# A change to a kernel

A Trainium2 kernel in raw Bass. Each change is traced through the code before it is run; then its result is given, and at the end why.

## The inputs

From the reference program:

~~~python
D_MODEL = 2048
BATCH = 1
SEQ = 256
DEPTH = 1
GLA_HEADS = 4
GLA_DK = 256
GLA_DV = 512
GLA_GATE_RANK = 16
GLA_GATE_TEMP = 16.0
GLA_CHUNK = 64
DSA_HEADS = 16
DSA_HEAD_DIM = 128
IDX_HEADS = 16
IDX_DIM = 64
DSA_TOPK = 256
DSA_QBLOCK = 128
MEM_LEN = 256
XATTN_HEADS = 4
XATTN_HEAD_DIM = D_MODEL // XATTN_HEADS
PEER_HEADS = 8
PEER_NKEYS = 128
PEER_NEXPERTS = PEER_NKEYS * PEER_NKEYS
PEER_KEY_DIM = 256
PEER_HALF = PEER_KEY_DIM // 2
PEER_TOPK = 16
PEER_BLOCK = 64
ROPE_THETA = 10000.0
RMS_EPS = 1e-6
IN_WIDTHS = (
    GLA_HEADS * GLA_DK,
    GLA_HEADS * GLA_DK,
    GLA_HEADS * GLA_DV,
    GLA_HEADS * GLA_DV,
    GLA_GATE_RANK,
    DSA_HEADS * DSA_HEAD_DIM,
    DSA_HEAD_DIM,
    DSA_HEAD_DIM,
    IDX_HEADS * IDX_DIM,
    IDX_DIM,
    IDX_HEADS,
    D_MODEL,
    D_MODEL,
)
IN_DIM = sum(IN_WIDTHS)
kernel_name = "hybrid_gla_dsa_peer_block"
_drawn_inputs = setup_inputs
def setup_inputs(seed: int = 0) -> dict:
    key = jax.random.key(seed)
    ks = jax.random.split(key, 24)
    f32 = jnp.float32
    D = D_MODEL
    L = DEPTH
    def nrm(k, shape, scale):
        return jax.random.normal(k, shape, f32) * scale
    def gain(k, shape):
        return 1.0 + 0.02 * jax.random.normal(k, shape, f32)
    return {
        "x": nrm(ks[0], (BATCH, SEQ, D), 1.0),
        "mem": nrm(ks[1], (BATCH, MEM_LEN, D), 1.0),
        "positions": jnp.broadcast_to(jnp.arange(SEQ, dtype=jnp.int32), (BATCH, SEQ)),
        "norm_mix_g": gain(ks[2], (L, D)),
        "w_in": nrm(ks[3], (L, D, IN_DIM), D ** -0.5),
        "gla_gate_w2": nrm(ks[4], (L, GLA_GATE_RANK, GLA_HEADS * GLA_DK), GLA_GATE_RANK ** -0.5),
        "gla_gate_b": nrm(ks[5], (L, GLA_HEADS * GLA_DK), 0.1),
        "gla_head_norm_g": gain(ks[6], (L, GLA_HEADS, GLA_DV)),
        "w_proj_gla": nrm(ks[7], (L, GLA_HEADS * GLA_DV, D), (GLA_HEADS * GLA_DV) ** -0.5),
        "w_proj_dsa": nrm(ks[8], (L, DSA_HEADS * DSA_HEAD_DIM, D), (DSA_HEADS * DSA_HEAD_DIM) ** -0.5),
        "w_out": nrm(ks[9], (L, D, D), D ** -0.5),
        "norm_x_g": gain(ks[10], (L, D)),
        "norm_mem_g": gain(ks[11], (L, D)),
        "w_xq": nrm(ks[12], (L, D, XATTN_HEADS * XATTN_HEAD_DIM), D ** -0.5),
        "w_xk": nrm(ks[13], (L, D, XATTN_HEADS * XATTN_HEAD_DIM), D ** -0.5),
        "w_xv": nrm(ks[14], (L, D, XATTN_HEADS * XATTN_HEAD_DIM), D ** -0.5),
        "w_xo": nrm(ks[15], (L, XATTN_HEADS * XATTN_HEAD_DIM, D), (XATTN_HEADS * XATTN_HEAD_DIM) ** -0.5),
        "norm_ffn_g": gain(ks[16], (L, D)),
        "peer_wq": nrm(ks[17], (L, D, PEER_HEADS * PEER_KEY_DIM), D ** -0.5),
        "peer_sub_keys": nrm(ks[18], (L, PEER_HEADS, 2, PEER_NKEYS, PEER_HALF), PEER_HALF ** -0.5),
        "peer_u": nrm(ks[19], (L, PEER_NEXPERTS, D), D ** -0.5),
        "peer_v": nrm(ks[20], (L, PEER_NEXPERTS, D), 0.5),
        "norm_final_g": gain(ks[21], (D,)),
    }
def setup_inputs(seed=0):
    import zlib
    import numpy as np
    out = dict(_drawn_inputs(seed))
    spreads = {}
    factors = {'gla_head_norm_g': 2.787,
     'norm_x_g': 4.819,
     'norm_mem_g': 3.886,
     'norm_final_g': 7.622,
     'norm_ffn_g': 5.867}
    for name, (base, spread) in spreads.items():
        noise = np.random.default_rng([zlib.crc32(name.encode()), seed]).standard_normal(out[name].shape)
        drawn = base * np.exp(spread * noise) if base else spread * noise
        out[name] = jnp.asarray(drawn.astype(out[name].dtype))
    for name, factor in factors.items():
        out[name] = (out[name] * factor).astype(out[name].dtype)
    return out
~~~

## The kernel

This version passes the check below. Parts that the changes do not touch are left out, as marked.

~~~python
from contextlib import ExitStack, contextmanager
import numpy as np
import concourse.bass as bass
from concourse import mybir
F32 = mybir.dt.float32
F32R = mybir.dt.float32r
I32 = mybir.dt.int32
U32 = mybir.dt.uint32
ALU = mybir.AluOpType
ACT = mybir.ActivationFunctionType
AX = mybir.AxisListType
P = 128
T = 256
TT = T // P
D = 2048
KT = D // P
CH = 256
UQ = 4
UK = KT // UQ
EPS = 1e-6
GLA_H, DK, DV, RANK = 4, 256, 512, 16
# ... lines 22 to 25 left out
PEER_H, NKEYS, PTOP = 8, 128, 16
# ... lines 27 to 38 left out
UNIT = 4
UNITS = T // UNIT
# ... lines 41 to 59 left out
GA = GL + 12
XK = GA + 8
WO = XK + 4
XV = WO + 4
XQ = XV + 4
XO = XQ + 4
# ... lines 66 to 68 left out
C_IDENT = 0
# ... lines 70 to 99 left out
        self.eng, self.sem, self.apart, self.base, self.n = eng, sem, apart, 0, 0
# ... lines 101 to 104 left out
        for ins in steps:
# ... lines 106 to 117 left out
class Apart:
    def __init__(self, eng, met):
        self.eng, self.met, self.value = eng, met, eng.alloc_register("wait_value")
    def __call__(self, sem, value):
        if isinstance(value, int):
            wait(self.eng, sem, value)
# ... lines 124 to 127 left out
def wait(eng, sem, value):
    if not isinstance(value, int) or value > 0:
        eng.wait_ge(sem, value)
def hybrid_block(nc, a):
    ctx = ExitStack()
    sems = {}
    def sem(name):
        if name not in sems:
            sems[name] = ctx.enter_context(nc.semaphore(name))
        return sems[name]
    base = (nc.sbuf_base + 63) // 64 * 64
    K = 1024
    def sb(name, shape, at, dt=F32):
        return nc.alloc_sbuf_tensor_at("b_" + name, [P] + list(shape), dt, offset=base + int(at))[:]
    RAW, HI, LO, ACTV, ATTN, HT, SCR, MRG, WRK, SML = (0, 32 * K, 48 * K, 64 * K, 96 * K, 128 * K, 144 * K, 160 * K,
                                                       176 * K, 192 * K)
    raw = sb("raw", [2 * UQ, UK, CH], RAW)
    w_hi = sb("w_hi", [UQ, UK, CH], HI, F32R)
# ... lines 146 to 151 stand in the diff
    scr = sb("scr", [KT, T], SCR)
    merged = sb("merged", [KT, T], MRG)
    xN = sb("xN", [TT, D], MRG)
    kcT = sb("kcT", [KT, T], MRG)
    vcN = sb("vcN", [TT, D], WRK)
    memN = sb("memN", [TT, D], SCR)
    memT = sb("memT", [KT, T], WRK)
    SMALLW = 3 * P + IDX_H + RANK
    ROWS = DH + IDX_H + RANK
    small_w = sb("small_w", [KT, SMALLW], ATTN)
# ... lines 162 to 256 left out
    assert base + s2 + 608 <= nc.sbuf_usable_end
    ident = consts[:, C_IDENT:C_IDENT + P]
    def const(n):
        return consts[:, n:n + 1]
    def mask(n):
# ... lines 262 to 267 stand in the diff
    units_used = sem("units_used")
    bank_free = [sem(f"bank_free{c}") for c in range(2)]
    def unit(p, c, q=0):
        return 8 * p + 4 * c + q
    def halves(x, m):
        return x.rearrange("p a (n s m) -> p (a n) s m", s=2, m=m)
    def load_pair(sp, apart, p, sources):
        for c, (w, col) in enumerate(sources):
            rows = w.rearrange("(q k p) n -> q p k n", q=UQ, p=P)
            for q in range(UQ):
                apart(w_split, unit(p, c, q) - 2 * UQ + 1)
                sp.dma_start(raw[:, UQ * c + q], rows[q][:, :, bass.ds(col, CH)]).then_inc(w_landed[UQ * c + q], 16)
    def split_high(act, p, c, quarters=range(UQ)):
        for q in quarters:
            act.wait_ge(w_landed[UQ * c + q], p * 16 + 16)
            wait(act, units_used, unit(p, c, q) - UQ + 1)
            act.activation(w_hi[:, q], raw[:, UQ * c + q], ACT.Copy).then_inc(w_high, 1)
    def split_low(dve, p, c, quarters=range(UQ)):
        for q in quarters:
            dve.wait_ge(w_high, unit(p, c, q) + 1)
            dve.tensor_tensor(w_lo[:, q], raw[:, UQ * c + q], w_hi[:, q].bitcast(F32), ALU.subtract).then_inc(w_split, 1)
    def multiply(pe, p, c, hi, lo, tokens_out=False, operand=None, behind=None):
        wait(pe, bank_free[c], p)
        for q in range(UQ):
            pe.wait_ge(w_split, unit(p, c, q) + 1)
            if operand is not None:
                operand_ready(pe, operand, q + 1)
            for n in range(2):
                for k in range(UK):
                    kt = UK * q + k
                    for t, (x, w) in enumerate(((hi, w_hi), (lo, w_hi), (hi, w_lo))):
                        if tokens_out:
                            lhs, rhs = x[:, kt, n * P:(n + 1) * P], w[:, q, k, :]
                        else:
                            lhs, rhs = w[:, q, k, n * P:(n + 1) * P], x[:, kt, :]
                        mm = pe.matmul(proj[c][:, n], lhs, rhs, start=(q == 0 and n == 0 and k == 0 and t == 0),
                                       stop=(q == UQ - 1 and k == UK - 1 and t == 2), skip_group_check=True)
# ... lines 305 to 310 stand in the diff
        split(eng, p, 1)
        evac(p, 0)
        if not last:
            split(eng, p + 1, 0)
        evac(p, 1)
    def nothing(p, c):
# ... lines 317 to 323 left out
    def squares(eng, tag, src, quarters, on_activation=True):
        for q in quarters:
            k = slice(4 * q, 4 * q + 4)
# ... lines 327 to 330 left out
    def sum_tiles(dve, tag):
# ... lines 332 to 335 left out
        dve.tensor_reduce(rstd, scr.rearrange("p k t -> p t k"), AX.X, ALU.add).then_inc(sem("tile_sums"), 1)
# ... lines 337 to 342 left out
    def norm_scale(dve, link, tag, src, row, quarters=range(4)):
# ... lines 344 to 353 left out
    def operand_high(act, tag, src, hi):
        for q in range(4):
            if tag in NORMS:
                normed(act, tag, q + 1)
            act.activation(hi[:, 4 * q:4 * q + 4], src[:, 4 * q:4 * q + 4], ACT.Copy).then_inc(sem("operand_high"), 1)
# ... lines 359 to 361 left out
    def operand_low(eng, tag, src, hi, lo, pool=False, quarters=range(4)):
# ... lines 363 to 368 left out
    def residual_high(act, i):
        act.wait_ge(bank_free[1], XO + i + 1)
# ... lines 371 to 385 left out
    def turn_in(pe, tag, src, steps=range(8)):
        before = nth(TURNED, tag, 8)
        for j in steps:
            wait(pe, sem("copied_in"), before + j - 3 if j > 3 else 0)
            for k in range(2):
                for t in range(TT):
                    mm = pe.transpose(bank[2 + j % 4][:, k * T + t * P:k * T + (t + 1) * P],
                                      src[:, t, (2 * j + k) * P:(2 * j + k + 1) * P], ident)
            mm.then_inc(sem("turned_in"), 1)
    def copy_in(act, tag, dst, steps=range(8)):
        before = nth(TURNED, tag, 8)
        for j in steps:
            act.wait_ge(sem("turned_in"), before + j + 1)
            act.activation(dst[:, 2 * j:2 * j + 2], bank[2 + j % 4].rearrange("p (k t) -> p k t", k=2),
                           ACT.Copy).then_inc(sem("copied_in"), 1)
# ... lines 401 to 407 left out
    def col_at(u):
        first = UNITS // 2
# ... lines 410 to 451 left out
    def over(eng, lo, hi, body):
        if hi - lo == 1:
            body(lo)
        else:
            with eng.Fori(lo, hi) as i:
                body(i)
# ... lines 458 to 474 left out
        for dst, name, w in ((0, "i_k", IDX_D), (IDX_D, "i_k", IDX_D), (P, "d_k", DH), (2 * P, "d_v", DH), (3 * P, "i_w", IDX_H),
                             (3 * P + IDX_H, "g_low", RANK)):
# ... lines 477 to 480 left out
        def stream(first, lo, hi, w, col=0):
# ... lines 482 to 494 left out
        for first, name in ((XK, "w_xk"), (WO, "w_out"), (XV, "w_xv"), (XQ, "w_xq"), (XO, "w_xo"), (PQ, "peer_wq")):
# ... lines 496 to 517 left out
    def _(pool):
        apart = Apart(pool, sem("keep_ready"))
        def drop_hidden(out, in_, fill, done):
            pool.affine_select(out=out[:, 0:P], in_=in_[:, 0:P], compare_op=ALU.is_ge, fill=fill, base=0,
                               pattern=[[-1, P]], channel_multiplier=1)
            pool.affine_select(out=out[:, P:3 * P], in_=in_[:, P:3 * P], compare_op=ALU.is_ge, fill=fill, base=P,
                               pattern=[[-1, T]], channel_multiplier=1).then_inc(done, 1)
# ... lines 525 to 537 left out
        pool.wait_ge(sem("h_rows"), 8)
# ... lines 539 to 541 left out
        def gather_rows(g):
            pool.wait_ge(sem("routed"), g + 1)
            for k in range(PTOP):
                at = g * PTOP + k
                if at == 0:
                    pool.wait_ge(units_used, unit(PQ, 0))
                if at == PTOP + RING // 2:
                    pool.wait_ge(units_used, unit(END, 0))
                if g == 0 and k >= RING // 2 or g == 1 and k < RING // 2:
                    pool.wait_ge(sem("dotted"), at - RING // 2 + 1)
                elif g > 1 or g == 1 and k >= RING:
                    pool.wait_ge(sem("dotted"), at - RING + 1)
# ... lines 554 to 557 left out
        def pool_cols():
            pool.wait_ge(sem("tables_turned"), 3)
            for u in cols_of("pool"):
                col_free(pool, u)
                for k in range(UNIT):
                    at = UNIT * u + k
# ... lines 564 to 581 left out
    def _(act):
        act.dma_start(consts, a["consts"]).then_inc(sem("consts_landed"), 16)
        for dst, src in ((gain_rows[G_MIX:G_X], a["norm_mix_g"][0].rearrange("(k p) -> k p", p=P)),
# ... lines 585 to 590 left out
            act.dma_start(dst, src).then_inc(sem("gains_landed"), 16)
# ... lines 592 to 595 left out
        act.activation(gains, bank[7][:, 0:G_ROWS], ACT.Copy).then_inc(sem("gains_ready"), 1)
# ... lines 597 to 602 left out
        def swap_halves(src, w, done):
# ... lines 604 to 606 left out
            ins.then_inc(done, 1)
# ... lines 608 to 615 left out
        act.activation(low_rows, rows[:, :, DH + IDX_H:], ACT.Copy).then_inc(sem("small_copied"), 1)
        def index_relu(s):
            for h in range(4 * s, 4 * s + 4):
                act.wait_ge(sem("idx_scored"), h + 1)
                wait(act, sem("idx_added"), h - 1)
# ... lines 621 to 648 left out
        def swap_queries(p, c):
            s = p * 2 + c
            multiplied(act, p, c)
            wait(act, sem("small_roped"), 2)
            wait(act, sem("roped"), s)
            swap_halves(proj[c], (IDX_D if chunk_in(s, 0, FIRST_DQ - 1) and isinstance(s, int) else DH) // 2, sem("swapped"))
            if isinstance(s, int) and 1 <= s <= FIRST_DQ:
                index_relu(s - 1)
            if isinstance(s, int) and s == 1:
                act.wait_ge(sem("low_turned"), 1)
                act.activation(g_low[0:RANK], bank[7][0:RANK, 0:T], ACT.Copy).then_inc(sem("low_copied"), 1)
# ... lines 660 to 666 left out
        def sigmoid_gate(p, c):
            multiplied(act, p, c)
            act.activation(sg[:, c], proj[c], ACT.Sigmoid).then_inc(bank_free[c], 1)
        def gate_step(first, gate_evac=sigmoid_gate):
            def step(i):
                evacuating(act, split_high, i * 2 + first, gate_evac)
                evacuating(act, split_high, i * 2 + first + 1, nothing)
# ... lines 674 to 687 left out
        def gla_head(h):
# ... lines 689 to 695 left out
            def evac_qk(p, c):
                multiplied(act, p, c)
                if c == 0:
                    wait(act, sem("gla_operand"), h)
                act.activation((qg, kg)[c], proj[c], ACT.Copy, scale=(DK ** -0.5, 1.0)[c]).then_inc(bank_free[c], 1)
            def evac_v(p, c):
                multiplied(act, p, c)
                act.activation(vg[:, :, c * CH:(c + 1) * CH], proj[c], ACT.Copy).then_inc(bank_free[c], 1)
            def evac_r(p, c):
                multiplied(act, p, c)
                act.activation(swish[:, 2 * c:2 * c + 2], proj[c], ACT.Silu).then_inc(bank_free[c], 1)
# ... lines 707 to 724 left out
            act.activation(att_hi[:, bass.ds(h * 4, 4)], onorm, ACT.Copy).then_inc(sem("gla_high"), 1)
# ... lines 726 to 739 left out
        evacuating(act, split_high, GA + 6, sigmoid_and_root)
        split_high(act, GA + 7, 1)
        act.wait_ge(units_used, unit(GA + 7, 0))
        operand_high(act, "mem", scr, act_hi)
        split_high(act, XK, 0)
        act.wait_ge(units_used, unit(XK, 0))
# ... lines 746 to 772 stand in the diff
            for t in range(TT):
                n = 2 * (h % 2) + t
                ins = act.activation(px[:, h % 2, t], bank[2 + h % 2][:, t * T:(t + 1) * T], ACT.Exp, scale=XD ** -0.5,
                                     bias=negmax[:, n:n + 1], accum_out=psums[:, n:n + 1])
            ins.then_inc(sem("cross_exp"), 1)
        def cross_copy_turned(h):
            act.wait_ge(sem("cross_turned"), h + 1)
            act.activation(pxT[:, h % 2], bank[4 + h % 2].rearrange("p (m t) -> p m t", m=2), ACT.Copy
                           ).then_inc(sem("cross_probsT"), 1)
        def cross_high(h):
            act.wait_ge(sem("cross_out"), h + 1)
            for n in range(2):
                ins = act.activation(act_hi[:, 4 * h + 2 * n:4 * h + 2 * n + 2], bank[6 + n].rearrange("p (e t) -> p e t", e=2),
                                     ACT.Copy)
            ins.then_inc(sem("cross_high"), 1)
        for h in range(XH):
            def evac(p, c, h=h):
                multiplied(act, p, c)
                wait(act, sem("cross_scored"), h - 1)
                act.activation(qx[:, h % 2, 2 * c:2 * c + 2], proj[c], ACT.Copy).then_inc(bank_free[c], 1)
# ... lines 793 to 799 left out
            evacuating(act, split_high, XQ + h, evac)
        cross_exp(XH - 1)
        cross_high(XH - 2)
        cross_copy_turned(XH - 1)
        cross_high(XH - 1)
# ... lines 805 to 811 stand in the diff
        def keys_out(n):
            act.wait_ge(sem("keys_turned"), n + 1)
            act.activation(skT[:, 4 * n:4 * n + 4], bank[6 + n % 2].rearrange("p (g n) -> p g n", g=4), ACT.Copy
                           ).then_inc(sem("keys_ready"), 1)
        for i in range(4):
            split_high(act, XO + i, 1)
            if i > 0:
                turned_rows(i - 1)
            if i > 1:
                keys_out(2 * i - 4)
                keys_out(2 * i - 3)
            split_high(act, XO + i + 1, 0)
            residual_high(act, i)
        def sims_out(j):
# ... lines 826 to 830 left out
            for t in range(TT):
                ins = act.activation(sims[:, t * PEER_H + j], view[:, :, t], ACT.Copy, scale=stat[:, 2 + t:3 + t])
            ins.then_inc(sem("sims_ready"), 1)
        def peer_out(j):
            i, c = divmod(j, 2)
            multiplied(act, PQ + i, c)
            wait(act, sem("peer_scored"), j - 1)
            act.activation(qp[:, c], proj[c], ACT.Copy).then_inc(bank_free[c], 1)
# ... lines 839 to 843 left out
        def copy_unit(u):
            act.wait_ge(sem("unit_spread"), u + 1)
            t, at = divmod(UNIT * u, P)
            act.activation(spread[:, t, :, at:at + UNIT].rearrange("p i t -> p t i"),
                           bank[u % 2].rearrange("p (t i) -> p t i", t=UNIT), ACT.Copy).then_inc(sem("spread_copied"), 1)
        apart_hot = Chain(act, sem("hot_step"), Apart(act, sem("consts_landed")))
        def distance(out, table, u):
            for k in range(UNIT):
                at = UNIT * u + k
# ... lines 853 to 857 left out
        def mark_unit(u):
            row = row_at(u)
            if u >= MADE_AHEAD:
                wait(act, sem("unit_spread"), u - ROWS_HELD + 1)
# ... lines 862 to 864 left out
        def make_unit(u):
# ... lines 866 to 868 left out
            for k in range(UNIT):
                at = UNIT * u + k
# ... lines 871 to 874 left out
        def turn_over(n, tables):
            act.wait_ge(sem("tables_in_bank"), n + 1)
            lo, hi = tables
            at = slice(0, P) if n < 2 else slice(P, T)
# ... lines 879 to 881 left out
        def expert_gelu(g):
            act.wait_ge(sem("dotted"), g * PTOP + PTOP)
            wait(act, sem("weights_ready"), g)
            act.activation(gelu, dots[:, g % 2], ACT.Gelu_apprx_tanh).then_inc(sem("gelu_ready"), 1)
        def last_gelu(part):
            act.wait_ge(sem("dotted"), (EARLY - 1) * PTOP + part.stop)
            wait(act, sem("weights_ready"), EARLY - 1)
            return act.activation(gelu[:, part], dots[:, (EARLY - 1) % 2, part], ACT.Gelu_apprx_tanh)
        def value_high(n):
# ... lines 891 to 894 left out
            act.activation(v_hi[:, n % 2], raw_half(n), ACT.Copy).then_inc(sem("v_high"), 1)
        def weights_high(b):
# ... lines 897 to 899 left out
            act.activation(hi, w, ACT.Copy).then_inc(sem("e_high"), 1)
# ... lines 901 to 950 left out
        last_gelu(slice(PTOP - 4, PTOP)).then_inc(sem("gelu_ready"), 1)
# ... lines 952 to 979 left out
    def _(pe):
# ... lines 981 to 985 left out
        pe.transpose(bank[7][:, 0:G_ROWS], gain_rows[0:G_ROWS], ident[0:G_ROWS, 0:G_ROWS]).then_inc(sem("gains_turned"), 1)
# ... lines 987 to 991 left out
        def small(out, lhs, rhs):
            for k in range(KT):
                normed(pe, "x", k // 4 + 1)
                mm = pe.matmul(out, lhs(k), rhs(k), start=(k == 0), stop=(k == KT - 1))
# ... lines 996 to 998 left out
        for t in range(TT):
            mm = small(bank[4][:, t * ROWS:(t + 1) * ROWS], lambda k: scr[:, k, t * P:(t + 1) * P],
                       lambda k: small_w[:, k, 2 * P:])
        mm.then_inc(sem("small_done"), 1)
        operand_ready(pe, "x")
        def index_scores(s):
            if s == 0:
                pe.wait_ge(sem("small_roped"), 2)
                pe.wait_ge(sem("small_copied"), 1)
                for t in range(TT):
                    mm = pe.transpose(bank[7][0:RANK, t * P:(t + 1) * P], low_rows[:, t], ident)
                mm.then_inc(sem("low_turned"), 1)
            pe.wait_ge(sem("roped"), s + 1)
            for h in range(4 * s, 4 * s + 4):
                wait(pe, sem("idx_relued"), h - 3)
# ... lines 1014 to 1026 left out
        def dsa_turn(j, par):
            for hh in range(2):
                n = 2 * par + hh
                pe.wait_ge(sem("dsa_probs"), j * 2 + hh + 1)
                for b in range(3):
                    mm = pe.transpose(bank[2 + n][:, b * P:(b + 1) * P], probs[:, n, b], ident)
                mm.then_inc(sem("dsa_turned"), 1)
        def dsa_values(j, par):
            for hh in range(2):
                n, b = 2 * par + hh, bank[6 + hh]
                pe.wait_ge(sem("dsa_probsT"), j * 2 + hh + 1)
                wait(pe, sem("dsa_operand"), j * 2 + hh - 1)
# ... lines 1039 to 1064 left out
        def gated(first, lo, hi):
            def step(i):
                for c in range(2):
                    multiply(pe, i * 2 + first, c, act_hi, act_lo)
                for c in range(2):
                    project(i * 2 + first + 1, c)
            over(pe, lo, hi, step)
        pe.wait_ge(sem("w2_landed"), 16)
        for n in range(8):
            mm = pe.matmul(bank[2 + n // 2][:, (n % 2) * T:(n % 2 + 1) * T], w2[0:RANK, n * P:(n + 1) * P], g_low[0:RANK],
                           start=True, stop=True)
        mm.then_inc(sem("gate_logits"), 1)
# ... lines 1077 to 1080 left out
        def gla_head(h):
            def scores(lo, hi):
                for lev in range(lo, hi):
# ... lines 1084 to 1086 left out
                    wait(pe, sem("gla_added"), h * 9 + lev - 2)
                    z = zlev[lev % 3] if lev < 8 else None
                    for blk in range(1 if lev == 0 else 2):
                        s = slice(blk * P, (blk + 1) * P)
                        for d in range(2):
                            lhs, rhs = (kg[:, d, s], qg[:, d, s]) if lev == 8 else (
                                z[:, d, s], z[:, d, P:T] if lev == 0 else z[:, d, s])
                            mm = pe.matmul(b[:, s], lhs, rhs, start=(d == 0), stop=(d == 1))
                    mm.then_inc(sem("gla_scored"), 1)
# ... lines 1096 to 1106 left out
            wait(pe, sem("gla_operand"), h)
            for e in range(4):
                b, o = bank[6 + e // 2], (e % 2) * T
                pe.matmul(b[:, o:o + T], vg[:, 0, e * P:(e + 1) * P], attn[:, 0:2], start=True, stop=False,
                          skip_group_check=True)
                mm = pe.matmul(b[:, o + P:o + T], vg[:, 1, e * P:(e + 1) * P], attn[:, 2], start=False, stop=True,
                               skip_group_check=True)
            mm.then_inc(sem("gla_out"), 1)
            for e in range(4):
                pe.wait_ge(sem("gla_squares"), h * 2 + e // 2 + 1)
                mm = pe.matmul(bank[5][:, 0:T], ones[:, 0:P], osq[:, e], start=(e == 0), stop=(e == 3))
            mm.then_inc(sem("gla_sums"), 1)
# ... lines 1119 to 1121 left out
        for c in range(2):
            multiply(pe, GA, c, act_hi, act_lo)
# ... lines 1124 to 1128 left out
        gated(GA, 1, 2)
        turn_in(pe, "mem", memN, range(4, 8))
        gated(GA, 2, 3)
        multiply(pe, GA + 6, 0, act_hi, act_lo)
        norm_sum(pe, "mem")
# ... lines 1134 to 1153 stand in the diff
                for k in range(4):
                    mm = pe.matmul(bank[2 + h % 2][:, t * T:(t + 1) * T], qx[:, h % 2, k, t * P:(t + 1) * P], kcT[:, 4 * h + k],
                                   start=(k == 0), stop=(k == 3))
            mm.then_inc(sem("cross_scored"), 1)
        def cross_turn(h):
            pe.wait_ge(sem("cross_probs"), h + 1)
            for m in range(2):
                for t in range(TT):
                    mm = pe.transpose(bank[4 + h % 2][:, m * T + t * P:m * T + (t + 1) * P], px[:, h % 2, t, m * P:(m + 1) * P],
                                      ident)
            mm.then_inc(sem("cross_turned"), 1)
        def cross_values(h):
            pe.wait_ge(sem("cross_probsT"), h + 1)
            wait(pe, sem("cross_operand"), h)
            for e in range(4):
                for m in range(2):
                    o = h * XD + e * P
                    mm = pe.matmul(bank[6 + e // 2][:, (e % 2) * T:(e % 2 + 1) * T], vcN[:, m, o:o + P], pxT[:, h % 2, m],
                                   start=(m == 0), stop=(m == 1))
            mm.then_inc(sem("cross_out"), 1)
        operand_ready(pe, "h2")
        for h in range(XH):
            multiply(pe, XQ + h, 0, att_hi, att_lo)
# ... lines 1177 to 1180 left out
            multiply(pe, XQ + h, 1, att_hi, att_lo)
            if h >= 1:
                cross_turn(h - 1)
        cross_logits(XH - 1)
        cross_values(XH - 2)
        cross_turn(XH - 1)
        cross_values(XH - 1)
# ... lines 1188 to 1198 stand in the diff
                pe.wait_ge(sem("keys_landed"), 16)
            wait(pe, sem("keys_ready"), n - 1)
            for k in range(4):
# ... lines 1202 to 1220 stand in the diff
                    o = (s * TT + t) * NKEYS
                    mm = pe.matmul(bank[2 + c][:, o:o + NKEYS], qp[:, c, s, t * P:(t + 1) * P], skT[:, 2 * j + s],
                                   start=True, stop=True)
            mm.then_inc(sem("peer_scored"), 1)
        def behind_first(j):
# ... lines 1226 to 1229 left out
        for j in range(2 * 4):
            multiply(pe, PQ + j // 2, j % 2, att_hi, att_lo, operand="h3" if j == 0 else None,
                     behind=lambda j=j: behind_first(j))
        peer_scores(2 * 4 - 1)
        def turn_tables(n, tables, t, copied):
            wait(pe, sem("spread_copied"), copied)
            for k, src in enumerate(tables):
                mm = pe.transpose(bank[0][:, k * P:(k + 1) * P], src[:, t * P:(t + 1) * P], ident)
            mm.then_inc(sem("tables_in_bank"), 1)
            pe.wait_ge(sem("tables_turned"), n + 1)
        def spread_unit(u):
# ... lines 1241 to 1251 left out
            for k in range(UNIT):
                mm = pe.matmul(bank[u % 2][:, k * P:(k + 1) * P], col_at(u)[:, k], row_at(u)[:, k], start=True,
                               stop=True)
            mm.then_inc(sem("unit_spread"), 1)
        def seed(banks):
            for n in banks:
                mm = pe.matmul(bank[n], ident, hN[:, n // 4, n % 4 * 512:(n % 4 + 1) * 512], start=True, stop=False,
                               skip_group_check=True)
            return mm
        def values(b, last=False):
            for n in range(4 * BATCH):
# ... lines 1263 to 1266 left out
                for parts, x, done in (((e_hi, e_lo), v_hi[:, v], "v_high_used"), ((e_hi,), v_lo[n % 4], "v_used")):
                    if done == "v_used":
                        pe.wait_ge(sem("v_split"), b * 4 * BATCH + n + 1)
                    for t in range(TT):
                        for e in parts:
                            for m in range(2):
                                mm = pe.matmul(bank[4 * t + 2 * v + m], e[:, slot, i, t * P:(t + 1) * P],
                                               x[:, m * 512:(m + 1) * 512], start=False,
                                               stop=(last and n >= 4 * BATCH - 2 and done == "v_used"), skip_group_check=True)
                    mm.then_inc(sem(done), 1)
# ... lines 1277 to 1299 left out
    def _(dve):
        link = Chain(dve, sem("vector_step"), Apart(dve, sem("ones_ready")))
# ... lines 1302 to 1325 left out
        def rope(src, n, cos_t, sin_t, out, done, bank_done=None):
            wide = [P, n, T]
# ... lines 1328 to 1331 left out
            dve.tensor_tensor(out, rot[:, 0:n], swap[:, 0:n], ALU.add).then_inc(done, 1)
# ... lines 1333 to 1336 left out
        def index_add(s):
            if s == 0:
                dve.wait_ge(sem("small_copied"), 1)
            for h in range(4 * s, 4 * s + 4):
                dve.wait_ge(sem("idx_relued"), h + 1)
                wait(dve, sem("idx_added"), h)
# ... lines 1343 to 1393 left out
        def rope_queries(p, c):
# ... lines 1395 to 1397 left out
            rope(proj[c], 2, *tabs, qbuf[:, c], sem("roped"), bank_free[c])
# ... lines 1399 to 1412 left out
        def branch_b(i):
            def merge_b(p, c):
                multiplied(dve, p, c)
                dve.tensor_tensor(merged[:, bass.ds(i * 4 + 2 * c, 2)], proj[c], sg[:, c], ALU.mult).then_inc(bank_free[c], 1)
# ... lines 1417 to 1435 left out
        link(dve.scalar_tensor_tensor(out=gz.rearrange(flat), in0=gz.rearrange(flat), scalar=0.0, in1=ge.rearrange(flat),
                                      op0=ALU.min, op1=ALU.subtract))
# ... lines 1438 to 1445 left out
        def gla_head(h):
# ... lines 1447 to 1452 left out
            def level_z(lev):
                m = P >> lev
                dve.wait_ge(sem("gla_decay"), h * 8 + lev + 1)
                wait(dve, sem("gla_scored"), h * 9 + lev - 2)
# ... lines 1457 to 1485 left out
            dve.wait_ge(bank_free[1], p + 1)
# ... lines 1487 to 1503 left out
            dve.wait_ge(bank_free[1], p + 3)
# ... lines 1505 to 1507 left out
            dve.tensor_tensor(att_lo[:, o], onorm, att_hi[:, o].bitcast(F32), ALU.subtract).then_inc(sem("gla_operand"), 1)
# ... lines 1509 to 1511 left out
        def merge_a(i):
            def evac(p, c):
                multiplied(dve, p, c)
                link(dve.tensor_tensor(sg[:, c], proj[c], sg[:, c], ALU.mult))
                m = merged[:, bass.ds(i * 4 + 2 * c, 2)]
                dve.tensor_tensor(m, m, sg[:, c], ALU.add).then_inc(bank_free[c], 1)
            return evac
        def branch_a(i):
            evacuating(dve, split_low, i * 2 + GA + 1, merge_a(i))
        for i in range(3):
            evacuating(dve, split_low, i * 2 + GA, nothing)
            branch_a(i)
        sum_tiles(dve, "mem")
        evacuating(dve, split_low, GA + 6, nothing)
        norm_scale(dve, link, "mem", memT, G_MEM, range(2))
        split_low(dve, GA + 7, 1)
        norm_scale(dve, link, "mem", memT, G_MEM, range(2, 4))
        operand_low(dve, "mem", scr, act_hi, act_lo)
        merge_a(3)(GA + 7, 0)
# ... lines 1531 to 1554 stand in the diff
            link(dve.tensor_reduce(m, bank[2 + h % 2].rearrange("p (t m) -> p t m", t=TT), AX.X, ALU.max))
            dve.tensor_scalar(m, m, -(XD ** -0.5), None, ALU.mult).then_inc(sem("cross_max"), 1)
        def cross_probs(h):
            n = 2 * (h % 2)
            dve.wait_ge(sem("cross_exp"), h + 1)
            link(dve.reciprocal(prec[:, n:n + 2], psums[:, n:n + 2]))
# ... lines 1561 to 1563 left out
        def cross_low(h):
            dve.wait_ge(sem("cross_high"), h + 1)
            for n in range(2):
                o = slice(4 * h + 2 * n, 4 * h + 2 * n + 2)
                ins = dve.tensor_tensor(act_lo[:, o], bank[6 + n].rearrange("p (e t) -> p e t", e=2), act_hi[:, o].bitcast(F32),
                                        ALU.subtract)
            ins.then_inc(sem("cross_operand"), 1)
        for h in range(XH):
# ... lines 1572 to 1575 left out
                    cross_max(h - 1)
                    cross_probs(h - 1)
            evacuating(dve, split_low, XQ + h, attend)
        cross_max(XH - 1)
        cross_low(XH - 2)
# ... lines 1581 to 1591 stand in the diff
                dve.wait_ge(sem("ffn_gain_landed"), 16 * TT)
            link(dve.scalar_tensor_tensor(out=xnN[:, t], in0=hN[:, t], scalar=stat[:, 2 + t:3 + t], in1=xnN[:, t], op0=ALU.mult,
                                          op1=ALU.mult))
        def top16(step, *rows):
            step(*[dve.max(v[:, 0:8], src) for v, i, src, rest in rows])
            step(*[dve.max_index(i[:, 0:8], v[:, 0:8], src) for v, i, src, rest in rows],
                 *[dve.match_replace(rest, v[:, 0:8], src, TAKEN) for v, i, src, rest in rows])
            step(*[dve.max(v[:, 8:16], rest) for v, i, src, rest in rows])
            step(*[dve.max_index(i[:, 8:16], v[:, 8:16], rest) for v, i, src, rest in rows])
        wide = [P, PTOP, PTOP]
        iota = consts[:, C_IOTA:C_IOTA + PTOP].unsqueeze(1).broadcast_to(wide)
        def route(g, between=lambda: None):
            def step(*steps):
                link.put(*steps)
                between()
                link.settle()
            at = slice(g * PTOP, (g + 1) * PTOP)
            isel = isel_all[:, :, at] if g < EARLY else isel_late
            top16(step, *[(tv[:, s], ti[:, s], sims[:, g, s], sc2[:, s]) for s in range(2)])
            wait(dve, sem("gate_exped"), g)
# ... lines 1612 to 1624 left out
            dve.scalar_tensor_tensor(out=idx_all[:, at], in0=isel[:, 0], scalar=float(NKEYS), in1=isel[:, 1],
                                     op0=ALU.mult, op1=ALU.add).then_inc(sem("routed"), 1)
# ... lines 1627 to 1654 left out
        def weigh(g):
            at = bass.ds(g * PTOP, PTOP)
            dve.wait_ge(sem("gelu_ready"), g + 1)
            dve.tensor_tensor(w_all[:, at], gelu, gates_all[:, at], ALU.mult).then_inc(sem("weights_ready"), 1)
        def mark_rows(u):
            dve.wait_ge(sem("unit_spread"), max(UNITS // 2, u - ROWS_HELD + 1))
            for k in range(UNIT):
                at = UNIT * u + k
# ... lines 1663 to 1707 left out
        dve.wait_ge(sem("h_rows"), 8)
        dve.tensor_reduce(stat[:, 0:2], gsum.rearrange("p (t n) -> p t n", t=TT), AX.X, ALU.add).then_inc(sem("row_summed"), 1)
# ... lines 1710 to 1725 left out
        done = 0
# ... lines 1727 to 1754 left out
        dve.tensor_reduce(stat[:, 6:8], gsum.rearrange("p (t n) -> p t n", t=TT), AX.X, ALU.add).then_inc(sem("out_summed"), 1)
# ... lines 1756 to 1780 left out
~~~

## The check

Each version is built for the chip and then run in the instruction-level simulator with its race detector on. The run must end, and the outputs must be finite and agree with the reference within bounds. A version can fail by a data race, a semaphore race, a deadlock, NaN or inf, wrong values, a read of memory that it has not written, or a refusal by the build. The simulator fills memory that was never written with NaN and refuses most reads of bytes that still belong to an earlier tile.

## Change 1, to the kernel above

~~~diff
--- before.py
+++ after.py
@@ -146,6 +146,9 @@
     w_lo = sb("w_lo", [UQ, UK, CH], LO, F32R)
     act_hi = sb("act_hi", [KT, T], ACTV, F32R)
     act_lo = sb("act_lo", [KT, T], ACTV + 16 * K, F32R)
+    w_both = sb("w_both", [2, UQ, UK, CH], HI, F32R)
+    act_both = sb("act_both", [2, KT, T], ACTV, F32R)
+    att_both = sb("att_both", [2, KT, T], ATTN, F32R)
     att_hi = sb("att_hi", [KT, T], ATTN, F32R)
     att_lo = sb("att_lo", [KT, T], ATTN + 16 * K, F32R)
     hT = sb("hT", [KT, T], HT)
@@ -262,6 +265,7 @@
         return consts[:, C_MASK + n * P:C_MASK + (n + 1) * P]
     bank = [nc.alloc_psum_tensor(f"bank{n}", [P, 512], F32)[:] for n in range(8)]
     proj = [bank[c].rearrange("p (n t) -> p n t", n=2) for c in range(2)]
+    twin = [[bank[c + 4 * n].rearrange("p (s t) -> p s t", s=2) for n in range(2)] for c in range(2)]
     w_landed = [sem(f"w_landed{s}") for s in range(2 * UQ)]
     w_high = sem("w_high")
     w_split = sem("w_split")
@@ -305,6 +309,24 @@
             mm.then_inc(units_used, 1)
             if q == 0 and behind is not None:
                 behind()
+    def multiply_twin(pe, p, c, both, tokens_out=False):
+        wait(pe, bank_free[c], p)
+        for q in range(UQ):
+            pe.wait_ge(w_split, unit(p, c, q) + 1)
+            for n in range(2):
+                cols = slice(n * P, (n + 1) * P)
+                for k in range(UK):
+                    kt = UK * q + k
+                    first, last = q == 0 and k == 0, q == UQ - 1 and k == UK - 1
+                    if tokens_out:
+                        wide = (both[:, 0, kt, cols], w_both[:, :, q, k, :])
+                        rest = (both[:, 1, kt, cols], w_hi[:, q, k, :])
+                    else:
+                        wide = (w_hi[:, q, k, cols], both[:, :, kt, :])
+                        rest = (w_lo[:, q, k, cols], both[:, 0, kt, :])
+                    pe.matmul(twin[c][n], *wide, start=first, stop=False, skip_group_check=True)
+                    mm = pe.matmul(twin[c][n][:, 0], *rest, start=False, stop=last, skip_group_check=True)
+            mm.then_inc(units_used, 1)
     def multiplied(eng, p, c):
         eng.wait_ge(units_used, unit(p, c + 1))
     def evacuating(eng, split, p, evac, last=False):
@@ -746,27 +768,29 @@
         act.wait_ge(bank_free[1], XK)
         operand_high(act, "merged", merged, att_hi)
         operand_ready(act, "merged")
-        def copy_out(dst, lead):
+        def copy_half(dst, lead):
             def evac(p, c):
                 multiplied(act, p, c)
-                act.activation(dst(p - lead, c), proj[c], ACT.Copy).then_inc(bank_free[c], 1)
+                for n in range(2):
+                    ins = act.activation(dst(p - lead, c, n), twin[c][n][:, 0], ACT.Copy)
+                ins.then_inc(sem("half_copied"), 1)
             return evac
         def run(first, lo, hi, evac):
             over(act, lo, hi, lambda i: evacuating(act, split_high, i + first, evac))
-        def keys_at(i, c):
-            return kcT[:, bass.ds(i * 4 + 2 * c, 2)]
-        def values_at(i, c):
-            return vcN[:, :, bass.ds(i * 2 * CH + c * CH, CH)]
-        run(XK, 0, 4, copy_out(keys_at, XK))
+        def keys_at(i, c, n):
+            return kcT[:, bass.ds(i * 4 + 2 * c + n, 1)].rearrange("p n t -> p (n t)")
+        def values_at(i, c, n):
+            return vcN[:, n, bass.ds(i * 2 * CH + c * CH, CH)]
+        run(XK, 0, 4, copy_half(keys_at, XK))
         run(WO, 0, 4, nothing)
         act.wait_ge(bank_free[1], XV)
         squares(act, "h2", hT, range(4))
-        run(XV, 0, 1, copy_out(values_at, XV))
-        run(XV, 1, 2, copy_out(values_at, XV))
+        run(XV, 0, 1, copy_half(values_at, XV))
+        run(XV, 1, 2, copy_half(values_at, XV))
         norm_root(act, "h2")
-        evacuating(act, split_high, XV + 2, copy_out(values_at, XV))
+        evacuating(act, split_high, XV + 2, copy_half(values_at, XV))
         operand_high(act, "h2", scr, att_hi)
-        run(XV, 3, 4, copy_out(values_at, XV))
+        run(XV, 3, 4, copy_half(values_at, XV))
         operand_ready(act, "h2")
         def cross_exp(h):
             act.wait_ge(sem("cross_max"), h + 1)
@@ -805,7 +829,7 @@
         def turned_rows(i):
             for t in range(TT):
                 act.wait_ge(sem("rows_turned"), 2 * i + t + 1)
-                b = bank[2 + 2 * (i % 2) + t]
+                b = bank[2 + t]
                 act.activation(scr[:, 2 * t:2 * t + 2].rearrange("p k t -> p (k t)"), b, ACT.Square,
                                accum_out=gsum[:, 4 * t + i:4 * t + i + 1])
                 act.activation(hN[:, t, i * 512:(i + 1) * 512], b, ACT.Copy).then_inc(sem("h_rows"), 1)
@@ -1134,20 +1158,20 @@
         multiply(pe, GA + 6, 1, act_hi, act_lo)
         for c in range(2):
             project(GA + 7, c)
-        def run(first, lo, hi, hi_op, lo_op, tokens_out=False):
+        def run(first, lo, hi, both, tokens_out=False):
             def step(i):
                 for c in range(2):
-                    multiply(pe, i + first, c, hi_op, lo_op, tokens_out)
+                    multiply_twin(pe, i + first, c, both, tokens_out)
             over(pe, lo, hi, step)
         operand_ready(pe, "mem")
-        run(XK, 0, 4, act_hi, act_lo)
+        run(XK, 0, 4, act_both)
         operand_ready(pe, "merged")
-        run(WO, 0, 4, att_hi, att_lo)
-        run(XV, 0, 1, act_hi, act_lo, True)
-        multiply(pe, XV + 1, 0, act_hi, act_lo, True)
+        run(WO, 0, 4, att_both)
+        run(XV, 0, 1, act_both, True)
+        multiply_twin(pe, XV + 1, 0, act_both, True)
         norm_sum(pe, "h2")
-        multiply(pe, XV + 1, 1, act_hi, act_lo, True)
-        run(XV, 2, 4, act_hi, act_lo, True)
+        multiply_twin(pe, XV + 1, 1, act_both, True)
+        run(XV, 2, 4, act_both, True)
         def cross_logits(h):
             pe.wait_ge(bank_free[1], XQ + h + 1)
             for t in range(TT):
@@ -1188,11 +1212,10 @@
         pe.wait_ge(sem("cross_operand"), XH)
         def turn_rows(i):
             pe.wait_ge(bank_free[1], XO + i + 1)
-            if i >= 2:
-                pe.wait_ge(sem("h_rows"), 2 * i - 2)
+            wait(pe, sem("h_rows"), 2 * i)
             for t in range(TT):
                 for k in range(4):
-                    mm = pe.transpose(bank[2 + 2 * (i % 2) + t][:, k * P:(k + 1) * P], hT[:, 4 * i + k, t * P:(t + 1) * P], ident)
+                    mm = pe.transpose(bank[2 + t][:, k * P:(k + 1) * P], hT[:, 4 * i + k, t * P:(t + 1) * P], ident)
                 mm.then_inc(sem("rows_turned"), 1)
         def turn_keys(n):
             if n == 0:
@@ -1202,19 +1225,19 @@
                 mm = pe.transpose(bank[6 + n % 2][:, k * P:(k + 1) * P], skN[:, 4 * n + k], ident)
             mm.then_inc(sem("keys_turned"), 1)
         for i in range(4):
-            multiply(pe, XO + i, 0, act_hi, act_lo)
+            multiply_twin(pe, XO + i, 0, act_both)
             if i > 0:
                 turn_rows(i - 1)
             if i > 1:
                 turn_keys(2 * i - 4)
                 turn_keys(2 * i - 3)
-            multiply(pe, XO + i, 1, act_hi, act_lo)
+            multiply_twin(pe, XO + i, 1, act_both)
         def peer_scores(j):
             i, c = divmod(j, 2)
             pe.wait_ge(bank_free[c], PQ + i + 1)
             if j == 0:
                 pe.wait_ge(sem("keys_ready"), 4)
-                pe.wait_ge(sem("h_rows"), 6)
+                pe.wait_ge(sem("h_rows"), 8)
             wait(pe, sem("sims_ready"), j - 1)
             for s in range(2):
                 for t in range(TT):
@@ -1531,24 +1554,37 @@
         split_low(dve, XK, 0)
         merge_a(3)(GA + 7, 1)
         operand_low(dve, "merged", merged, att_hi, att_lo)
-        def run(first, lo, hi, evac=None):
-            def step(i):
-                def add_residual(p, c):
-                    multiplied(dve, p, c)
-                    r = hT[:, bass.ds(i * 4 + 2 * c, 2)]
-                    dve.tensor_tensor(r, r, proj[c], ALU.add).then_inc(bank_free[c], 1)
-                evacuating(dve, split_low, i + first, evac or add_residual)
-            over(dve, lo, hi, step)
-        run(XK, 0, 4, nothing)
-        run(WO, 0, 4)
-        run(XV, 0, 1, nothing)
+        def halves_added(done, c, out):
+            dve.wait_ge(sem("half_copied"), done)
+            for n in range(2):
+                ins = dve.tensor_tensor(out(n), out(n), twin[c][n][:, 1], ALU.add)
+            ins.then_inc(bank_free[c], 1)
+        def residual_added(p, c, i):
+            multiplied(dve, p, c)
+            r = [hT[:, 4 * i + 2 * c + n] for n in range(2)]
+            link(*[dve.tensor_tensor(r[n], r[n], twin[c][n][:, 1], ALU.add) for n in range(2)])
+            for n in range(2):
+                ins = dve.tensor_tensor(r[n], r[n], twin[c][n][:, 0], ALU.add)
+            ins.then_inc(bank_free[c], 1)
+        def keys_out(p, c):
+            halves_added(2 * (p - XK) + c + 1, c, lambda n: kcT[:, 4 * (p - XK) + 2 * c + n])
+        def values_out(p, c):
+            at = (2 * (p - XV) + c) * CH
+            halves_added(8 + 2 * (p - XV) + c + 1, c, lambda n: vcN[:, n, at:at + CH])
+        for i in range(4):
+            evacuating(dve, split_low, XK + i, keys_out)
+        for i in range(4):
+            evacuating(dve, split_low, WO + i, lambda p, c, i=i: residual_added(p, c, i))
+        evacuating(dve, split_low, XV, values_out)
         sum_tiles(dve, "h2")
-        run(XV, 1, 2, nothing)
+        evacuating(dve, split_low, XV + 1, values_out)
         norm_scale(dve, link, "h2", hT, G_X, range(2))
         split_low(dve, XV + 2, 1)
+        values_out(XV + 2, 0)
         norm_scale(dve, link, "h2", hT, G_X, range(2, 4))
         split_low(dve, XV + 3, 0)
-        run(XV, 3, 4, nothing)
+        values_out(XV + 2, 1)
+        evacuating(dve, split_low, XV + 3, values_out)
         def cross_max(h):
             dve.wait_ge(sem("cross_scored"), h + 1)
             m = negmax[:, 2 * (h % 2):2 * (h % 2) + 2]
@@ -1581,11 +1617,7 @@
         cross_probs(XH - 1)
         cross_low(XH - 1)
         for i in range(4):
-            def add_residual(p, c, i=i):
-                multiplied(dve, p, c)
-                r = hT[:, 4 * i + 2 * c:4 * i + 2 * c + 2]
-                dve.tensor_tensor(r, r, proj[c], ALU.add).then_inc(bank_free[c], 1)
-            evacuating(dve, split_low, XO + i, add_residual)
+            evacuating(dve, split_low, XO + i, lambda p, c, i=i: residual_added(p, c, i))
             residual_low(dve, i)
         def norm_rows(t):
             if t == 0:
~~~

### Trace

1. The hunks in order.
   - Three F32R aliases: w_both at HI, act_both at ACTV, att_both at ATTN.
   - `twin`: c=0 uses banks 0 and 4, c=1 uses banks 1 and 5.
   - `multiply_twin`: writes those banks and increments units_used.
   - ACT `copy_half`: copies half 0, increments the new half_copied; no longer increments bank_free.
   - `turned_rows` and `turn_rows`: banks 2+t instead of 2..5, with an h_rows wait of 2*i.
   - PE `run` and the XO loop call `multiply_twin`; peer_scores waits h_rows 8 instead of 6.
   - DVE `halves_added`, `residual_added`, keys_out and values_out replace `run` and add_residual; the loops are unrolled.

2. Aliases. w_hi is UQ*UK*CH*4 = 4*4*256*4 = 16 KiB at 32K, and w_lo sits at 48K, so `w_both[:, 0]` is w_hi and `w_both[:, 1]` is w_lo. act_hi is 16*256*4 = 16 KiB at 64K with act_lo at +16K; att is the same at 96K. The writers include split_high, split_low, operand_high/low and cross_high/low, all into F32R views of the same bytes. No new space is taken, and dtype and layout agree.

3. Matmul shapes. Wide, features out: stationary `w_hi[:, q, k, cols]` [128,128], moving `both[:, :, kt, :]` [128,2,256], output [128,2,256] = 512 fp32, one bank. The Trainium skill's PSUM page sets exactly that limit, 2 KiB per output. The moving inner step is one element, the outer step 4096 elements, within a row of 8192. Tokens out uses `w_both[:, :, q, k, :]` with the same extents. Half 0 gets hi·hi, half 1 one cross product, and `rest` adds the other cross product to half 0: w_lo·hi for features, lo·w_hi for tokens. Their sum equals the three products of `multiply`.

4. Accumulation flags. Does a start for n=1 clear n=0? At q=0,k=0, n=0 starts in bank c and n=1 in bank c+4, separate banks. Wide clears and writes all 512 columns; `rest` with start=False then adds to half 0. At k=1 wide has start=False and adds to both halves. Half 1 never sees stop=True, since only `rest` has `stop=last`. By the skill, last_mm has no observable effect. gla_head's printed matmuls likewise leave columns o:o+P without a stop under skip_group_check. The flags come out right.

5. Counts of units_used and w_split. One increment per q, on the last matmul of n=1,k=3; TensorE matmuls complete in program order, so it covers all of the unit. The wait `unit(p, c, q) + 1` on w_split implies w_hi too, since split_low waits w_high. Closed.

6. Evacuation at XK. ACT for (XK,0): multiplied, copies n=0 and n=1, half_copied 1. DVE keys_out waits 2*0+0+1 = 1, then reads half 1 of banks 0 and 4. (XK,1) waits 2; (XK+3,1) waits 8; XV,0 waits 8+0+0+1 = 9; (XV+3,1) waits 16. ACT makes 8 copies in XK, none in WO, 8 in XV, in order c=0, c=1 each trip. Do ACT and DVE meet in one bank? ACT's increment is on the n=1 copy behind the n=0 copy on a strict FIFO, and DVE starts after it; ACT's next copy is from the other c. PE returns only after bank_free[c], which DVE's n=1 add now increments once per (p,c). The former ACT increment is gone, so the count still grows by one.

7. Deadlock. ACT order: split_high(p,1), copy(p,0), split_high(p+1,0), copy(p,1). DVE: split_low(p,1), keys_out(p,0), split_low(p+1,0), keys_out(p,1). PE (p+1,0) needs bank_free[0] ≥ p+1, coming from keys_out(p,0), which precedes split_low(p+1,0). split_high(p+1,0) last quarter waits for PE units of (p,1), which need bank_free[1] ≥ p from the previous trip. No cycle. At XV+2, DVE runs norm_scale(range(2)), split_low(XV+2,1), values_out(XV+2,0), norm_scale(2..4), split_low(XV+3,0), values_out(XV+2,1), then evacuating XV+3. ACT runs norm_root before evacuating XV+2, and reaches operand_high h2 after both copies; split_high(XV+3,0) does not need norm_scale(2..4). Each DVE wait has its ACT producer already able to proceed.

8. WO and XO. residual_added: the two half-1 adds go through link, whose body is `for ins in steps`, then half 0 is added to the same r[n]. The read-after-write goes through the chain's wait. Each tensor_tensor has one PSUM input, as the skill demands. ACT does `nothing` in WO, and `act.wait_ge(bank_free[1], XV)` before squares covers DVE's final add; residual_high waits bank_free[1] similarly.

9. Who else holds banks 4 and 5? turn_in mem writes banks 2..5; copy_in reads precede memT, its norm, and `operand_ready(pe, "mem")`, so XK is behind them. Cross uses bank 4+h%2; before it, `multiply(XQ,0)` waits bank_free[0] and cross_logits waits bank_free[1], covering the XV reads. Before XO, `pe.wait_ge(sem("cross_operand"), XH)` follows cross_high(3), which on ACT follows cross_copy_turned(3), so bank 5 is drained. The bank that norm_sum(h2) writes between (XV+1,0) and (XV+1,1) is on a left-out line; if it were 4 or 5 it would clobber, but nothing printed says so.

10. turn_rows on banks 2 and 3. i=0: no wait, and the earlier cross logits were consumed. i=1 waits h_rows 2, i=2 waits 4, i=3 waits 6; turned_rows(i) gives two each, so the banks are drained before reuse. On ACT turned_rows(i-1) lies in trip i and needs only rows_turned from PE in that trip; no circular wait. peer_scores(0) writes bank 2 and now waits for all 8, correct since row 3 is there too. turn_rows(3) and turned_rows(3) sit on left-out lines; a hang would need ACT to place turned_rows(3) behind sims_out(0), which is not shown.

11. Regions written by two engines now. kcT overlays merged: ACT passes `operand_ready(act, "merged")` before copying, so its source is finished. vcN overlays memT, consumed into scr before operand mem. PE reads kcT and vcN after the bank_free waits whose increments follow DVE's adds. `at:at+CH` ends at (2*3+1)*256+256 = 2048 = D. hT[:, 4*3+2+1] is 15, the last tile.

12. Forecast: no printed line yields a fault. The riskiest new access is the PE write of banks 2 and 3 in peer_scores and turn_rows, closed by h_rows 8 and 2*i; next is the ACT/DVE sharing of twin banks, closed by half_copied. Remaining doubt is norm_sum's bank and the placement of turned_rows(3). A pass is expected.

Verdict before the run: it passes the check (chance of passing: 80 in 100).

### Result

The version read memory that it had not written, or went out of bounds.

~~~text
RuntimeError: Attempt to read data for sbuf tensor b_act_both_55 (id: 12) accessed memory that's potentially conflicting with
  - b_act_hi_52 (line 141, 
~~~

## Trying a fix

The refused read is through `b_act_both_55`. The owner it names is `b_act_hi_52`, and line 141 is the `return` in `sb`; the rest is cut. The change allocates `act_both` as another tensor at ACTV, while `operand_high` and `operand_low` write those bytes as `act_hi` and `act_lo`. At XK, `wide` is the first matmul to read `both[:, :, kt, :]`; no write through `act_both` precedes it, so the bytes still belong to the separate tensors. Equal address, dtype and layout do not transfer them. A repair must give writers and readers one tensor. Slicing the halves from each `_both` tensor does so at the declarations, leaving every use alone. `att_both` would fail likewise at WO, and `w_both` at XV, so all three pairs are mended.

~~~diff
--- before.py
+++ after.py
@@ -143,13 +143,10 @@
                                                        176 * K, 192 * K)
     raw = sb("raw", [2 * UQ, UK, CH], RAW)
-    w_hi = sb("w_hi", [UQ, UK, CH], HI, F32R)
-    w_lo = sb("w_lo", [UQ, UK, CH], LO, F32R)
-    act_hi = sb("act_hi", [KT, T], ACTV, F32R)
-    act_lo = sb("act_lo", [KT, T], ACTV + 16 * K, F32R)
     w_both = sb("w_both", [2, UQ, UK, CH], HI, F32R)
+    w_hi, w_lo = w_both[:, 0], w_both[:, 1]
     act_both = sb("act_both", [2, KT, T], ACTV, F32R)
+    act_hi, act_lo = act_both[:, 0], act_both[:, 1]
     att_both = sb("att_both", [2, KT, T], ATTN, F32R)
-    att_hi = sb("att_hi", [KT, T], ATTN, F32R)
-    att_lo = sb("att_lo", [KT, T], ATTN + 16 * K, F32R)
+    att_hi, att_lo = att_both[:, 0], att_both[:, 1]
     hT = sb("hT", [KT, T], HT)
     scr = sb("scr", [KT, T], SCR)
~~~

Each half keeps its address, shape and dtype, and is now a slice of the tensor that the wide matmuls read, so ownership agrees. Space and semaphore counts stay the same. Static slices of `sb` results are already sliced, bitcast and rearranged elsewhere. The remaining risk is a fault hidden behind this early stop: the bank of `norm_sum`, the left-out placement of `turned_rows(3)`, or the race check on the strided `w_both` reads. A pass remains likelier than not. Chance of passing: 73 in 100.

The patched version passed the check.

The pass confirms one allocation per pair and shows no second fault; it was not run on a chip. The patch only quiets the check: addresses, instructions and waits stay as they were. It gives up no overlap and no part of the change. The slices of `w_both` and `att_both` were not tested alone. The forecast's worries about `norm_sum` and `turned_rows(3)` were guesses at left-out lines.

## Why change 1 failed

The deciding rule comes from the check's statement, "refuses most reads of bytes that still belong to an earlier tile", and from the message: bytes belong to the tensor through which they were written. Before the change, the matmuls in `multiply` read `w_hi`, `w_lo` and the operands under the same names that their writers used.

On a chip, the code gives both names the same addresses and the printed waits order writes before reads, so only the checker objects to this. No chip run is shown.

The trace in hindsight. Step 2 went wrong. It computed that `w_both[:, 0]` is `w_hi`, and then took the writers to go "all into F32R views of the same bytes." They were not views of one tensor: each name came from its own `sb(...)` call, which calls `nc.alloc_sbuf_tensor_at` under a separate name. Asking who writes each new name before its first read would have shown the fault, since no printed line writes through `act_both`, `w_both` or `att_both`.

Step 12 was also wrong that "no printed line yields a fault": the printed allocations and the reads in `multiply_twin` yield it. It ranked the reuse of banks 2 and 3 as the riskiest access and did not list the aliases at all. Step 7's statement that each DVE wait has its ACT producer able to proceed rests partly on left-out bodies, but the patched version passes with that code unchanged, so no deadlock showed. The shapes of step 3, the start flags of step 4 and the `half_copied` counts of step 6 hold, and the patched version keeps that code.

To carry over. When a change adds a second allocated tensor over bytes whose writers keep the old name, check whether the simulator tracks ownership by tensor: matching addresses, dtype and order do not make a read through the new name legal, whereas slices of one allocation do.
